# Hybrid attention and convolution block with seven-product matmuls on split fp32

A Trainium2 kernel in Tile, and a series of changes to it. Each change is traced through the code, then its result is given.

The kernel splits each fp32 operand into a high and a low part and multiplies them on the tensor engine in groups of two output column blocks. `mixed_product` walks an order of eight or sixteen pairs of 128-row blocks; an unmarked pair takes eight plain products, and a pair marked `*` or `+` takes seven products, four of them on precomputed combinations of the operand, which `s_of` looks up in `places` or in a list or dict of combination tiles. A group keeps four `"acc"` banks and four `"tmp"` helper banks in PSUM, which `on_helpers` and the loop over `QUARTERS` read out. Other work, such as convolution taps, norms and combinations, waits as closures in `later`, and `fill` emits a few of them from the left after each unit. Tile pools give out the slots and the framework orders all accesses.

## The inputs

The reference program's inputs, by name, type and shape:

~~~text
x: float32 [1, 256, 4096]
p: float32 [1, 1, 256, 256]
norm_in_g: float32 [1, 4096]
w_in: float32 [1, 4096, 14336]
rel_table: float32 [1, 16, 513]
w_dw: float32 [1, 31, 2048]
b_dw: float32 [1, 2048]
conv_ln_g: float32 [1, 2048]
conv_ln_b: float32 [1, 2048]
w_pw: float32 [1, 2048, 2048]
b_pw: float32 [1, 2048]
attn_out_g: float32 [1, 2048]
conv_out_g: float32 [1, 2048]
w_out: float32 [1, 4096, 4096]
ple_norm_g: float32 [1, 4096]
w_ple_gate: float32 [1, 4096, 4096]
b_ple_gate: float32 [1, 4096]
w_ple: float32 [1, 256, 4096]
final_g: float32 [4096]
~~~

## The kernel

This version passes the check below. Parts that the changes do not touch are left out, as marked.

~~~python
from collections import deque
from contextlib import ExitStack, contextmanager
from functools import partial
import concourse.bass as bass
import concourse.tile as tile
from concourse import mybir
from concourse.masks import make_identity
from concourse._compat import with_exitstack
F32 = mybir.dt.float32
F32R = mybir.dt.float32r
AF = mybir.ActivationFunctionType
ALU = mybir.AluOpType
AX = mybir.AxisListType
P = 128
NB = 512
KC = 2
WARM = (5, 3, 2)
EPS = 1e-6
NEG = -1e30
@with_exitstack
def hybrid_block(
    ctx: ExitStack,
# ... lines 23 to 43 left out
):
    nc = tc.nc
    _, T, D = x.shape
    NH = T // P
    AW = attn_out_g.shape[1]
    CW = conv_out_g.shape[1]
    H = rel_table.shape[1]
    HD = AW // H
    TAPS = w_dw.shape[1]
    PAD = TAPS - 1
    PLE = p.shape[3]
    KD = D // P
    KCW = CW // P
    GH = NB // HD
    MAXR = (rel_table.shape[2] - 1) // 2
    assert HD == P and NH == 2
    sides = [tc.nc.default_side, bass.opposite_side(tc.nc.default_side)]
    def pool(name, bufs, stack=ctx, side=0, **kw):
        return stack.enter_context(tc.tile_pool(name=name, bufs=bufs, side=sides[side], **kw))
# ... lines 63 to 73 left out
    def tmp_psum():
        return ps_tmp.tile([P, 512], F32, tag="tmp", name="tmp_ps")
    pin = tc.keep_in_program_order
    gin_rows = spool.tile([KD, P], F32, tag="s", name="gin_rows")
# ... lines 78 to 81 left out
    x_first = act.tile([P, NH, NB], F32, tag="act", name="xin")
    def two_columns(w, kb, col, apart):
        rows = w[kb * P : (kb + 1) * P, :]
        return bass.AP(
            tensor=rows.tensor, offset=rows.offset + col,
            ap=[list(rows.ap[0]), [apart, 2], [1, NB]],
        )
    w_first = [wpool.tile([P, 2, NB], F32, tag="w", name="wt") for _ in range(2)]
# ... lines 90 to 96 left out
    idle = spool.tile([P, NB], mybir.dt.bfloat16, tag="pT", name="idle")
    nc.vector.memset(idle, 0.0)
    idle_out = cpool.tile([P, 1], F32, name="idle_out")
    pin(nc.scalar.activation(idle_out, idle[:, :1], AF.Sigmoid))
    idle_ps = tmp_psum()
    def warm(n):
        for _ in range(n):
            pin(nc.tensor.matmul(idle_ps, idle[:, :P], idle, start=True, stop=True))
    warm(WARM[0])
    ident = cpool.tile([P, P], F32, name="ident")
    make_identity(nc, ident)
    mean_w = spool.tile([P, P], F32, name="mean_w", bufs=1)
    nc.gpsimd.memset(mean_w, 1.0 / CW)
    mhalf = cpool.tile([P, NH], F32, name="mhalf")
    nc.gpsimd.memset(mhalf, -0.5)
    def rsqrt(dst, src, n):
        nc.vector.tensor_scalar(dst, src, 1.0 / n, EPS, ALU.mult, ALU.add)
        nc.gpsimd.tensor_tensor(dst, dst, mhalf[:, : dst.shape[1]], ALU.pow)
# ... lines 115 to 117 left out
    g_in = cpool.tile([P, KD], F32, name="g_in")
    pin(nc.vector.tensor_copy(g_in, gin_ps[:, :KD]))
    def big_tile(pool=None):
        return (pool or big).tile([P, 4, 2, T], F32R, tag="big", name="big_t")
    def split_from_psum(dst, i, src, scale):
        hi, lo = dst[:, i, 0, :], dst[:, i, 1, :]
        return (
# ... lines 125 to 129 left out
    last_transpose = []
    def transposed(src, blocks, then=lambda ins: None):
        pt = tmp_psum()
        for i, b in enumerate(blocks):
# ... lines 134 to 144 left out
    def fill(n):
        for _ in range(min(n, len(later))):
            later.popleft()()
    def weight_parts(w, col, k0, kc, tiles=None):
        wt = wpool.tile([P, KC, NB], F32, tag="w", name="wt")
        nc.sync.dma_start(
            wt[:, :kc, :],
            w[k0 * P : (k0 + kc) * P, col : col + NB].rearrange("(k q) n -> q k n", q=P),
        )
        return parts_of(wt, kc, tiles)[0]
    def part_tiles():
        return [wpool.tile([P, KC, NB], F32R, tag=tag, name=tag, bufs=3) for tag in ("wh", "wl")]
    def parts_of(wt, kc, tiles=None):
        if tiles is None:
            tiles = part_tiles()
# ... lines 160 to 168 left out
    def high_and_minus(wt):
        wh = wpool.tile([P, KC, NB], F32R, tag="wh", name="wh", bufs=3)
        nc.scalar.copy(wh, wt)
        low = spool.tile([P, KC, NB], F32R, tag="stage", name="low")
        nc.scalar.activation(low, wh.bitcast(F32), AF.Identity, scale=-1.0)
        return wh, low
    recent = []
    @contextmanager
    def queued_behind(made):
        with ExitStack() as queued:
            for ins in made:
                queued.enter_context(tc.issue_after(ins.ins))
            yield
    def accumulate(acc, h, lhs, kb, wh, wl, k, kblocks, then=lambda ins: None):
        t, i = lhs[kb // 4], kb % 4
        xh = t[:, i, 0, h * P : (h + 1) * P]
# ... lines 185 to 193 left out
    def product(w, col, lhs, kblocks, pool=None, tag="acc", fills=2):
        acc = [
            (pool or ps_acc).tile([P, NB], F32, tag=tag, name=f"acc{h}") for h in range(NH)
        ]
        for k0 in range(0, kblocks, KC):
            kc = min(KC, kblocks - k0)
            wh, wl = weight_parts(w, col, k0, kc)
            for k in range(kc):
                for h in range(NH):
                    accumulate(acc[h], h, lhs, k0 + k, wh, wl, k, kblocks)
            fill(fills)
        return acc
    def sum_rows():
        return [spool.tile([P, NB], F32, tag="row", name="comb", bufs=3) for _ in range(2)]
    def combined_parts(dst, at, s, a, a01, a11, g, then=lambda ins: None, at_places=None):
        a00, a10 = a[:, :P], a[:, P:]
        s3, s5, s2, s4 = (s[:, i * P : (i + 1) * P] for i in range(4))
# ... lines 211 to 226 left out
        return split
    def combine(dst, at, pts, g):
        a, s = sum_rows()
        nc.scalar.activation(a[:, :T], pts[0], AF.Identity, scale=g[:, :1])
        combined_parts(dst, at, s, a[:, :T], pts[1][:, :P], pts[1][:, P:], g[:, 1:2])()
    def combine_again(dst, at, t, i, rows, then=lambda ins: None, at_places=None):
        a, s = rows
        then(
            nc.vector.tensor_tensor(
                a.rearrange("q (i t) -> q i t", t=T), t[:, i : i + 2, 0, :].bitcast(F32),
                t[:, i : i + 2, 1, :].bitcast(F32), ALU.add,
            )
        )
        return combined_parts(
            dst, at, s, a[:, :T], a[:, T : T + P], a[:, T + P :], 1.0, then, at_places
        )
    def comb_tile(combs, n_kept=0):
        if len(combs) < D // NB // 2 - 1 + n_kept:
            combs.append(big_tile(more))
        else:
            combs.append(keep.tile([P, 4, 2, T], F32R, tag="comb", name="comb_t"))
    def operand(src, g, c, tiles, combs, pool=None, combined=True):
        t = big_tile(pool)
        if c % 2 == 0:
            comb_tile(combs)
        for pair in range(2):
# ... lines 253 to 256 left out
            if pair == 0 and combined:
                combine(combs[c // 2], 2 * (c % 2), pts, g[:, :2])
        tiles.append(t)
    def pair_parts(src):
        tiles = [upool.tile([P, 2, NB], F32R, tag=tag, name=tag) for tag in ("uh", "ul")]
        return parts_of(src, 2, tiles)[0]
    def units(text):
        return [
            (int(u.rstrip("*+-")), "".join(f for f in "*+" if f in u), "-" in u)
            for u in text.split()
        ]
    dense = units("1 0* 3 2* 5 4* 6* 7 8* 9 10* 11 12* 14* 13 15")
    denser = units("1 0* 3 2* 5 4* 13* 7- 6*- 8* 10*- 9 12* 14* 11 15")
    first = units("0 1 3 5 7 9 11 13 15 2* 8 4* 10 6* 12 14")
    early = units("1 3 5 0+ 7 9 2+ 11 13 4+ 15 8 6+ 10 12 14")
    early_five = units("1 3 5 0+ 7 9 2+ 11 4* 13 6+ 15 8* 10 12 14")
    early_six = units("1 3 5 0+ 7 2* 9 4+ 11 6* 13 8+ 15 10* 12 14")
    early_seven = units("1 3 5 0+ 7 2* 9 4+ 11 6* 13 8+ 10* 15 12* 14")
    early_fills = (5, 6, 1, 5, 6, 1, 5, 6, 1, 5, 6, 1, 2, 5, 5, 4)
    six_fills = (6, 6, 1, 5, 1, 5, 1, 5, 1, 5, 1, 5, 1, 6, 7, 7)
    seven_fills = (6, 6, 1, 5, 1, 5, 1, 5, 1, 5, 1, 2, 5, 2, 5, 7)
    norm = units("1 3 5 7 9 11 0+ 13 2* 15 4+ 8 6* 10 12 14")
    norm_fills = (7, 8, 8, 8, 6, 4, 2, 3, 2, 3, 2, 2, 0, 6, 5, 5)
    final = units("1 0* 3 2* 5 4* 6* 7 8* 9 10* 12* 11 13 14 15")
    late = units("1 3 5 7 9 11 13 15 0* 2 4* 6 8* 10* 12 14")
    def spare_places(tiles):
        return [[t[:, 0, q, P:] for q in range(2)] for t in tiles]
    places = {}
    def combine_into_places(pair, tiles):
        rows = sum_rows()
        places[pair] = spare_places(tiles[:4])
        t, i = tiles[pair // 2], pair % 2 * 2
        combine_again(None, None, t, i, rows, at_places=places[pair])()
    def mixed_product(
        w, col, lhs, comb, order, on_helpers, ahead=None, fills=(0,), on_begin=None, apart=NB,
        left=(), begin=None, after_sevens=lambda: None,
    ):
        c = [[ps_acc.tile([P, NB], F32, tag="acc", name=f"acc{h}{j}") for j in range(2)] for h in range(NH)]
        helper = {}
        begun, ends = set(), {}
        n_left = len(left) // 2
        for n, (_, seven, _) in enumerate(order[: len(order) - n_left]):
            for name in ("P1", "P5", "P6", "P7", "P2", "P3", "P4") if seven else ("P2", "P3", "P4", "X"):
                ends[name] = n
        banks = {"P2": c[0][0], "P3": c[0][1], "P4": c[1][0], "X": c[1][1]}
        made, held = [], []
        def add_left(h, js, out=None, cols=slice(None)):
            for m in range(0, len(held), 2):
                for j in js:
                    dst = c[h][j] if out is None else out[:, cols]
                    for i, (kb, (wh, wl)) in enumerate(held[m : m + 2]):
                        xh, xl = block(kb, h)
                        for kind, (a, b) in enumerate(((xh, wh), (xl, wh), (xh, wl))):
# ... lines 310 to 315 left out
                            )
        def add(name, x, w2, n, final, kinds=range(3), then=lambda ins: None):
            for kind in kinds:
                a, b = ((x[0], w2[0]), (x[1], w2[0]), (x[0], w2[1]))[kind]
                made.append(
                    nc.tensor.matmul(
                        banks[name], a, b, start=name not in begun,
                        stop=final and ends[name] == n and kind == 2 and not (left and name in "P2 P3 P4"),
                    )
                )
                begun.add(name)
                then(made[-1])
        def block(kb, h):
            t = lhs[kb // 4]
            return [t[:, kb % 4, q, h * P : (h + 1) * P] for q in range(2)]
        def add_plain(n, k, wh, wl, **kw):
            pair = order[n][0]
            for j in range(2):
                for h in range(NH):
                    name = (("P2", "P3"), ("P4", "X"))[h][j]
                    add(name, block(2 * pair + k, h), (wh[:, j], wl[:, j]), n, k == 1, **kw)
        waiting = []
        def add_waiting(n):
            while waiting and waiting[0][0] <= n:
                waiting.pop(0)[1]()
        sums = {}
        def sums_ahead(n):
            for m in range(n, min(n + 3, len(order))):
                if order[m][1] != "+" or m in sums:
                    continue
                ua = sums[m] = upool.tile([P, 2, NB], F32, tag="u", name="ua")
                rows = w[2 * order[m][0] * P : (2 * order[m][0] + 1) * P, :]
                step = P * rows.ap[0][0]
                def columns(first, step):
                    return bass.AP(
                        tensor=rows.tensor, offset=rows.offset + first,
                        ap=[list(rows.ap[0]), [step, 2], [1, NB]],
                    )
# ... lines 354 to 361 left out
        for n, (pair, seven, by_dma) in enumerate(order):
# ... lines 363 to 367 left out
            for k in range(2):
                wt = wpool.tile([P, 2, NB], F32, tag="w", name="wt")
# ... lines 370 to 381 left out
            if not seven:
                add_plain(n, 0, *parts_of(wts[0], 2)[0])
                if by_dma:
# ... lines 385 to 388 left out
                    add_plain(n, 1, wh, low, kinds=range(2))
                    waiting.append((n + 1, partial(add_plain, n, 1, wh, low, kinds=(2,))))
                else:
                    add_plain(n, 1, *parts_of(wts[1], 2)[0])
                add_waiting(n)
                fill(fills[n % len(fills)])
                continue
            begins = not helper
            if begins:
                for name in ("P1", "P5", "P7", "P6"):
                    helper[name] = ps_tmp.tile([P, NB], F32, tag="tmp", name=f"acc_{name}")
# ... lines 400 to 406 left out
            else:
                ua = ub = upool.tile([P, 2, NB], F32, tag="u", name="ua")
                plus(ua[:, 0], w0[:, 0], w0[:, 1])
                plus(ua[:, 1], w0[:, 1], w1[:, 1])
            with queued_behind(before if seven == "+" else ()):
                uah, ual = pair_parts(ua)
            if by_dma:
                w1h, w1l = high_and_minus(w1)
                nc.gpsimd.dma_start(
                    w1l, two_columns(w, 2 * pair + 1, col, apart), accum_op=ALU.add
                )
            else:
                w1h, w1l = parts_of(w1, 2)[0]
            if seven == "*" and not sums:
                ub = upool.tile([P, 2, NB], F32, tag="u", name="ub")
            plus(ub[:, 0], ua[:, 0], w1[:, 1])
            plus(ub[:, 1], ub[:, 0], w1[:, 0])
            ubh, ubl = pair_parts(ub)
            first = len(made)
            def s_of(i):
                if pair in places:
                    return places[pair][i]
                t, at = comb[pair] if isinstance(comb, dict) else (comb[pair // 4], pair % 4)
                return [t[:, at + i // 2, q, (i % 2) * P : (i % 2 + 1) * P] for q in range(2)]
            k0, k1 = 2 * pair, 2 * pair + 1
            add("P1", block(k0, 0), (w0h[:, 0], w0l[:, 0]), n, True)
            add("P5", s_of(1), (uah[:, 0], ual[:, 0]), n, True)
            add("P7", s_of(0), (uah[:, 1], ual[:, 1]), n, True)
            for name, x, j in (("P2", block(k1, 0), 0), ("P3", s_of(3), 1)):
                part = partial(add, name, x, (w1h[:, j], w1l[:, j]), n, True)
                part(kinds=range(2 if by_dma else 3))
                if by_dma:
                    waiting.append((n + 1, partial(part, kinds=(2,))))
            add("P6", s_of(2), (ubh[:, 0], ubl[:, 0]), n, True)
            add("P4", block(k1, 1), (ubh[:, 1], ubl[:, 1]), n, True)
            add_waiting(n)
            if begins and on_begin:
                on_begin()
            if begins:
                tc.add_manual_dep(
# ... lines 447 to 450 left out
            if n == last_seven:
                on_helpers(helper)
                after_sevens()
            fill(fills[n % len(fills)])
        after.close()
        return (c, add_left) if left else c
    tt, stt = nc.vector.tensor_tensor, nc.vector.scalar_tensor_tensor
    QUARTERS = ((0, 0), (1, 0), (0, 1), (1, 1))
    def helper_sums(helper, z):
        nc.scalar.copy(z[1][0], helper["P1"])
        tt(z[1][0], helper["P6"], z[1][0], ALU.add)
        tt(z[0][1], helper["P5"], z[1][0], ALU.add)
        tt(z[1][0], helper["P7"], z[1][0], ALU.add)
        tt(z[1][1], helper["P5"], z[1][0], ALU.add)
    def sum_tiles(*homes):
        homes = homes or (dict(tag="stage"),) * 2
        t = [spool.tile([P, NH, NB], F32, name="z", **kw) for kw in homes]
        return t, [[t[j][:, h] for j in range(2)] for h in range(NH)]
    def scaled_pair(w, col, apart, order, r, fills, homes=(), **kw):
        t, z = [], []
        def on_helpers(helper):
            for dst, src in zip((t, z), sum_tiles(*homes)):
                dst.extend(src)
            nc.scalar.activation(z[0][0], helper["P1"], AF.Identity, scale=r[:, :1])
            helper_sums(helper, z)
            for h, j in QUARTERS[1:]:
                nc.scalar.activation(z[h][j], z[h][j], AF.Identity, scale=r[:, h : h + 1])
        c = mixed_product(w, col, xT, xS, order, on_helpers, fills=fills, apart=apart, **kw)
        for h, j in QUARTERS:
            stt(
                z[h][j], c[h][j], r[:, h : h + 1], z[h][j],
                ALU.mult, ALU.subtract if j else ALU.add,
            )
        return t
    def square_sum(dst, src, scale=1.0):
        junk = spool.tile([P, NB], mybir.dt.bfloat16, tag="junk", name="junk", bufs=1)
        to = junk.rearrange("q (g d) -> q g d", d=src.shape[2]) if len(src.shape) == 3 else junk[:, : src.shape[1]]
        return nc.scalar.activation(to, src, AF.Square, scale=scale, accum_out=dst)
    def rstd_of(partial, n, name):
        r = cpool.tile([P, partial.shape[1]], F32, name=name)
        nc.vector.tensor_reduce(r, partial, AX.X, ALU.add)
        rsqrt(r, r, n)
        return r
    ssq_x = cpool.tile([P, NH, D // NB], F32, name="ssq_x")
    xT = []
    xS = {}
    for c in range(0, 4, 2):
        if c:
            t = upool.tile([P, 4, 2, T], F32R, tag="big", name="big_t", bufs=1)
        else:
            t = keep.tile([P, 4, 2, T], F32R, tag="comb", name="comb_t")
        xS.update({2 * c: (t, 0), 2 * c + 2: (t, 2)})
    r_x = cpool.tile([P, NH], F32, name="r_x")
    def combinations(c, then=lambda ins: None):
        rest = []
        def begin():
            rows = spool.tile([P, 2, NB], F32, tag="stage", name="comb")
            rest.append(
                combine_again(*xS[2 * c], xT[c], 0, (rows[:, 0], rows[:, 1]), then)
            )
        return begin, lambda: rest.pop()()
    def first_pairs(add):
        xin, weights, made = [x_first], [w_first], {}
        n_x = D // NB
        def load(n):
            weights.append([])
            for k in range(2):
                t = wpool.tile([P, 2, NB], F32, tag="w", name="wt")
                pin(nc.sync.dma_start(t, two_columns(w_in0, 2 * first[n][0] + k, o_a, o_g - o_a)))
                weights[n].append(t)
            if n < n_x:
                t = act.tile([P, NH, NB], F32, tag="act", name="xin")
# ... lines 523 to 525 left out
        def parts(n, k):
            made[n, k], both = parts_of(weights[n][k], 2)
            for ins in both:
                pin(ins)
        def high(k, cols=slice(0, 2)):
            pin(nc.vector.tensor_copy(made[0, k][0][:, cols], w_first[k][:, cols]))
        def low(k):
            wh, wl = made[0, k]
            pin(nc.vector.tensor_tensor(wl, w_first[k], wh.bitcast(F32), ALU.subtract))
        def operands(c, *banks):
            pts = [zip(blocks, transposed(xin[c], blocks, then=pin)) for blocks in banks]
            for b, pt in (one for turn in zip(*pts) for one in turn):
                both = split_from_psum(xT[c], b, pt, g_in[:, 4 * c + b : 4 * c + b + 1])
                last[:] = [*(pin(i) for i in both), *last_transpose]
        def products(n, k, *kinds):
            for kind in kinds or (range(3),):
                add(n, k, *made[n, k], kinds=kind, then=pin)
# ... lines 543 to 563 left out
        for n in range(1, n_x + 1):
# ... lines 565 to 578 left out
            if n < n_x:
                xT.append(big_tile())
                operands(n, (0, 1), (2, 3))
                parts(n + 1, 1)
            if n == n_x - 1:
                behind[:] = last
            products(n, 1, *split)
        nc.vector.tensor_reduce(r_x, ssq_x, AX.X, ALU.add)
        rsqrt(r_x, r_x, D)
        later.extend(combinations(0))
        return n_x + 1, behind
    rows = [(conv_ln_g, KCW), (conv_ln_b, KCW), (b_dw, KCW), (attn_out_g, AW // P),
            (conv_out_g, KCW), (ple_norm_g, KD)]
    n_rows = sum(n for _, n in rows)
    at = [sum(n for _, n in rows[:i]) for i in range(len(rows))]
    prm_rows = spool.tile([n_rows, P], F32, tag="s", name="prm_rows")
    DWC = 4
    DWR = TAPS * KCW // DWC
    dw_rows = spool.tile([DWR, DWC, P], F32, tag="hd", name="dw_rows", bufs=5)
    taps = w_dw[0].rearrange("t (b j q) -> (t b) j q", j=DWC, q=P)
    parameter_loads = [
        (prm_rows[r0 : r0 + n, :], src[0].rearrange("(k q) -> k q", q=P))
        for (src, n), r0 in zip(rows, at)
    ] + [
        (dw_rows[lo:hi], taps[lo:hi])
        for lo, hi in ((0, DWR // 32 * 32), (DWR // 32 * 32, DWR))
    ]
    prm = cpool.tile([P, n_rows], F32, name="prm")
    ln_g, ln_b, bdw, ga, gc, gp = (prm[:, a : a + n] for a, (_, n) in zip(at, rows))
    dw = spool.tile([P, KCW, TAPS], F32, name="dw", bufs=1)
    def parameters(then):
# ... lines 610 to 620 left out
        then(
            nc.vector.tensor_copy(
                dw.rearrange("q (b j) t -> q j t b", j=DWC),
                dps[:, : DWC * DWR].rearrange("q (j t b) -> q j t b", j=DWC, t=TAPS),
            )
        )
    conv = []
    def conv_tap(cv, uT, i, b, k):
        if k == PAD:
            nc.vector.tensor_scalar(
                cv[:, i, :], uT[:, i, :], dw[:, b, k : k + 1], bdw[:, b : b + 1], ALU.mult, ALU.add
            )
        else:
            nc.vector.scalar_tensor_tensor(
                cv[:, i, PAD - k :], uT[:, i, : T + k - PAD], dw[:, b, k : k + 1],
                cv[:, i, PAD - k :], ALU.mult, ALU.add,
            )
    def comb_place(where, tag, **kw):
        return where.tile([P, 2, 2, T], F32R, tag=tag, name="comb_x", **kw), 0
    def more_combinations(pair):
        if pair in (7, 9, 11):
            c = (pair + 1) // 2
            xS[2 * c] = comb_place(act, "act") if c < 6 else comb_place(spool, "hd", bufs=5)
            later.extendleft(reversed(combinations(c)))
    def glu_conv(c):
        if c == 0:
            sg, gate = scaled_pair(
                w_in0, o_a, o_g - o_a, first, r_x, (1,), begin=first_pairs
            )
        else:
            sg, gate = scaled_pair(
                w_in0, o_a + c * NB, o_g - o_a,
                *((early, r_x, early_fills) if c == 1 else (early_seven, r_x, seven_fills)),
                ahead=more_combinations if c == 2 else None,
            )
        for h in range(NH):
            nc.scalar.activation(gate[:, h, :], gate[:, h, :], AF.Sigmoid)
            tt(sg[:, h, :], sg[:, h, :], gate[:, h, :], ALU.mult)
        uT = spool.tile([P, 4, T], F32, tag="hd", name="uT", bufs=5)
        for pair in range(2):
            pt = tmp_psum()
            for i in range(2):
                for h in range(NH):
                    b = 2 * pair + i
                    nc.tensor.transpose(
                        pt[:, i * T + h * P : i * T + (h + 1) * P],
                        sg[:, h, b * P : (b + 1) * P],
                        ident,
                    )
            nc.scalar.copy(
                uT[:, 2 * pair : 2 * pair + 2, :], pt.rearrange("q (i t) -> q i t", t=T)
            )
        cv = act.tile([P, 4, T], F32, tag="act", name="cv")
        for i in range(4):
            for k in reversed(range(TAPS)):
                later.append(partial(conv_tap, cv, uT, i, 4 * c + i, k))
        conv.append(cv)
    uS = []
    def layer_norm_swish():
        add = nc.vector.tensor_tensor
        st = {}
        def fold(s):
            add(s[:, :2, :], s[:, :2, :], s[:, 2:, :], ALU.add)
            add(s[:, 0, :], s[:, 0, :], s[:, 1, :], ALU.add)
            return s[:, 0, :]
        def stat(key, m, scale=1.0):
            st[key] = cpool.tile([P, T], F32, tag="ln_stat", name=key)
            nc.scalar.activation(st[key], m, AF.Identity, scale=scale)
        def mean(s):
            m = tmp_psum()
            nc.tensor.matmul(m[:, :T], mean_w, fold(s), start=True, stop=True)
            stat("mu", m[:, :T])
        def total(c):
            if c == 0:
                st["s"] = hd_tile("lnsum")
                add(st["s"], conv[0], conv[1], ALU.add)
            elif c > 1:
                add(st["s"], st["s"], conv[c], ALU.add)
        def center(c, i):
            cv = conv[c]
            nc.vector.tensor_tensor(cv[:, i, :], cv[:, i, :], st["mu"], ALU.subtract)
        def square(c):
            s = hd_tile("sq")
            nc.scalar.activation(s, conv[c], AF.Square)
            if c == 0:
                st["q"] = s
            else:
                add(st["q"], st["q"], s, ALU.add)
        def variance(s):
# ... lines 710 to 716 left out
            st["r"] = cpool.tile([P, NH], F32, name="r_ln")
# ... lines 718 to 725 left out
        def swish(c, i):
            cv, b = conv[c], 4 * c + i
            nc.vector.tensor_tensor(cv[:, i, :], cv[:, i, :], st["rs"], ALU.mult)
            nc.scalar.activation(
                cv[:, i, :], cv[:, i, :], AF.Silu,
                scale=ln_g[:, b : b + 1], bias=ln_b[:, b : b + 1],
            )
# ... lines 733 to 756 left out
    ssq_a = cpool.tile([P, NH, AW // NB], F32, name="ssq_a")
# ... lines 758 to 772 left out
    def attention(g):
        qT, kT, v, bias = qs[g], ks.pop(g), vs.pop(g), biases.pop(g)
        y = qT.rearrange("q g (h d) -> q h g d", h=NH)
        for hd in range(GH):
            sp = tmp_psum()
            nc.tensor.matmul(sp[:, :P], qT[:, hd, :P], kT[:, hd, :P], start=True, stop=True)
            nc.tensor.matmul(sp[:, P : P + T], qT[:, hd, P:], kT[:, hd, :], start=True, stop=True)
            s = spool.tile([P, P + T], F32, tag="s", name="s")
            nm = spool.tile([P, NH], F32, tag="nm", name="nm")
            den = spool.tile([P, NH], F32, tag="den", name="den")
            for h, (lo, hi) in enumerate(((0, P), (P, P + T))):
                n = hi - lo
                nc.vector.scalar_tensor_tensor(
                    s[:, lo:hi], sp[:, lo:hi], HD ** -0.5, bias[:, hd, n - 1 :: -1],
                    ALU.mult, ALU.add,
                )
                nc.vector.tensor_reduce(nm[:, h : h + 1], s[:, lo:hi], AX.X, ALU.max, negate=True)
                nc.scalar.activation(
                    s[:, lo:hi], s[:, lo:hi], AF.Exp, bias=nm[:, h : h + 1],
                    accum_out=den[:, h : h + 1],
                )
            nc.vector.reciprocal(den, den)
            pt = tmp_psum()
            for j in range(3):
                nc.tensor.transpose(pt[:, j * P : (j + 1) * P], s[:, j * P : (j + 1) * P], ident)
            pT = spool.tile([P, 3 * P], F32, tag="pT", name="pT")
            nc.scalar.copy(pT, pt[:, : 3 * P])
            o = tmp_psum()
            vc = slice(hd * HD, (hd + 1) * HD)
            nc.tensor.matmul(o[:, :HD], pT[:, :P], v[:, 0, vc], start=True, stop=True)
            nc.tensor.matmul(o[:, HD : 2 * HD], pT[:, P : 2 * P], v[:, 0, vc], start=True, stop=False)
            nc.tensor.matmul(o[:, HD : 2 * HD], pT[:, 2 * P :], v[:, 1, vc], start=False, stop=True)
            for h in range(NH):
                nc.scalar.activation(
                    y[:, h, hd], o[:, h * HD : (h + 1) * HD], AF.Identity, scale=den[:, h : h + 1]
                )
        for h in range(NH):
            square_sum(ssq_a[:, h, g : g + 1], y[:, h])
        y_a.append(y)
    qs, ks, vs, biases = {}, {}, {}, {}
    def hd_tile(name):
        return spool.tile([P, GH, T], F32, tag="hd", name=name, bufs=5)
    def load_bias(g):
        bias = biases[g] = hd_tile("bias")
        span = 2 * MAXR + 1
        nc.sync.dma_start(
            bias,
            bass.AP(
                tensor=rel_table.tensor,
                offset=rel_table.offset + g * GH * span + MAXR + P - (T - 1),
                ap=[[1, P], [span, GH], [1, T]],
            ),
        )
        nc.gpsimd.memset(bias[: P // 2, :, : P // 2], NEG)
    home = dict(tag="hd", bufs=5)
    def queries_of(g, st):
        qs[g] = act.tile([P, GH, T], F32, tag="act", name="qT")
        to_heads(st, qs[g])
    def keys_of(g, st):
        ks[g] = hd_tile("kT")
        to_heads(st, ks[g])
    def heads(*parts, order=None, fills=early_fills, **kw):
        cols = [o + g * NB for o, g in parts]
        tiles = scaled_pair(
            w_in0, cols[0], cols[1] - cols[0], order or early, r_x, fills,
            homes=[home if o == o_v else dict(tag="stage") for o, _ in parts], **kw
        )
        for (o, g), t in zip(parts, tiles):
            if o == o_v:
                vs[g] = t
            else:
                (queries_of if o == o_q else keys_of)(g, t)
    def open_late():
        nonlocal more
        first_sums.close()
        more = pool("more", 4)
    n_g = H // GH
    assert n_g == CW // NB == 4
    glu_conv(0)
    glu_conv(1)
    load_bias(0)
    heads((o_q, 0), (o_k, 0))
    heads((o_v, 0), (o_v, 1))
    attention(0)
    glu_conv(2)
    load_bias(1)
    heads((o_q, 1), (o_k, 1))
    attention(1)
    glu_conv(3)
    moved = comb_place(spool, "hd", bufs=5)
    nc.scalar.copy(moved[0], xS[10][0])
    xS[10] = moved
    load_bias(2)
    heads((o_q, 2), (o_k, 2))
    heads((o_q, 3), (o_v, 2), order=early_six, fills=six_fills)
    attention(2)
    layer_norm_swish()
    load_bias(3)
    heads((o_k, 3), (o_v, 3), order=norm, fills=norm_fills, after_sevens=open_late)
    attention(3)
    r_a = rstd_of(ssq_a, AW, "r_a")
    def broadcast_row(src, n0, n, **kw):
        kw = kw or dict(tag="row", bufs=3)
        t = spool.tile([P, n], F32, name="row", **kw)
        nc.sync.dma_start(
            t, bass.AP(tensor=src.tensor, offset=src.offset + n0, ap=[[0, P], [1, n]])
        )
        return t
    fill(len(later))
    point = units("1 3 4 5 0* 6 2* 7"), units("0 1 2 3 4 5 6 7")
    uC = {}
    for c in range(2):
        uC[2 * c] = act.tile([P, 2, 2, T], F32R, tag="act", name="comb_u"), 0
        scratch = spool.tile([P, 2, NB], F32, tag="stage", name="comb")
# ... lines 887 to 890 left out
    ssq_c = cpool.tile([P, NH, CW // NB], F32, name="ssq_c")
    for c0, order in zip(range(0, CW // NB, 2), point):
# ... lines 893 to 895 left out
        def y_tiles():
            ys.extend(act.tile([P, NH, NB], F32, tag="act", name="y_c") for _ in range(2))
        def on_helpers(helper):
            y_tiles()
            z.extend([ys[j][:, h, :] for j in range(2)] for h in range(NH))
            tt(z[0][0], helper["P1"], rows[0], ALU.add)
            helper_sums(helper, z)
            for h, j in QUARTERS[1:]:
                tt(z[h][j], z[h][j], rows[j], ALU.subtract if j else ALU.add)
        acc = mixed_product(w_pw[0], c0 * NB, uS, uC, order, on_helpers)
        if not z:
            y_tiles()
        for h, j in QUARTERS:
            y = ys[j][:, h, :]
            if z:
                tt(y, acc[h][j], y, ALU.subtract if j else ALU.add)
            else:
                tt(y, acc[h][j], rows[j], ALU.add)
            square_sum(ssq_c[:, h, c0 + j : c0 + j + 1], y)
        y_c.extend(ys)
    nc.scalar.activation(idle_out, ssq_c[:, 0, 1:2], AF.Silu)
    r_c = rstd_of(ssq_c, CW, "r_c")
    xS = [xS[0][0]]
    for c in range(2, D // NB):
        if c % 2 == 0:
            comb_tile(xS, 1)
        combine_again(xS[c // 2], 2 * (c % 2), xT[c], 0, sum_rows())()
    combine_into_places(13, xT)
    def gated(ys, c0, col, r_y, order, ahead):
        z = []
        def on_helpers(helper):
            z.extend(sum_tiles()[1])
            nc.scalar.copy(z[0][0], helper["P1"])
            helper_sums(helper, z)
        acc = mixed_product(w_in0, col + c0 * NB, xT, xS, order, on_helpers, ahead=ahead, fills=(2,))
        for h, j in QUARTERS:
            zz, y = z[h][j], ys[c0 + j][:, h]
            tt(zz, acc[h][j], zz, ALU.subtract if j else ALU.add)
            nc.scalar.activation(zz, zz, AF.Silu, scale=r_x[:, h : h + 1])
            if len(y.shape) == 3:
                zz = zz.rearrange("q (g d) -> q g d", d=HD)
            later.append(partial(stt, y, y, r_y[:, h : h + 1], zz, ALU.mult, ALU.mult))
    def before_last(make):
        return lambda pair: make(0) if pair == dense[-1][0] else None
    yT, yS = [], []
    def y_ahead(pair):
        while len(yT) < min(pair // 2 + 2, D // NB):
            c = len(yT)
            if c == D // NB - 2:
                fill(len(later))
            y, g, at = (y_a[c], ga, 4 * c) if c < len(y_a) else (y_c[c - len(y_a)], gc, 4 * (c - len(y_a)))
            operand(
                y, g[:, at : at + 4], c, yT, yS, None if c else more, combined=c < D // NB - 1
            )
        if pair == late[9][0]:
            rest = []
            later.append(
                lambda: rest.append(combine_again(yS[-1], 2, yT[-1], 0, sum_rows()))
            )
            later.append(lambda: rest.pop()())
    for ys, o_z, r_y in ((y_a, o_za, r_a), (y_c, o_zc, r_c)):
        for c0 in range(0, len(ys), 2):
            last = ys is y_c and c0 + 2 == len(ys)
            gated(
                ys, c0, o_z, r_y, denser,
                before_last(y_ahead) if last else None,
            )
    hs, hT, hS = [], [], []
    pT = []
    def embedding():
        pin = spool.tile([P, NH, PLE], F32, tag="row", name="pin", bufs=3)
        nc.sync.dma_start(pin, p[0, 0].rearrange("(h q) n -> q h n", q=P))
        pT.append(big_tile(more))
        for b, pt in enumerate(transposed(pin, range(PLE // P))):
            split_from_psum(pT[0], b, pt, 1.0)
    def h_ahead(pair):
        while len(hT) < min(pair // 2 + 2, D // NB):
            c = len(hT)
            operand(hs[c], gp[:, 4 * c : 4 * c + 4], c, hT, hS)
            if len(hT) == D // NB:
                embedding()
    ssq_h = cpool.tile([P, NH, D // NB], F32, name="ssq_h")
    for c0 in range(0, D // NB, 2):
        for j in range(2):
            hc = act.tile([P, NH, NB], F32, tag="act", name="hc")
            c = c0 + j
            nc.sync.dma_start(
                hc, x[0, :, c * NB : (c + 1) * NB].rearrange("(h q) n -> q h n", q=P)
            )
            hs.append(hc)
        def on_helpers(helper):
            _, z = sum_tiles()
            h00, h01, h10, h11 = (hs[c0 + j][:, h, :] for h in range(NH) for j in range(2))
            tt(h00, helper["P1"], h00, ALU.add)
            helper_sums(helper, z)
            tt(h01, h01, z[0][1], ALU.subtract)
            tt(h10, h10, z[1][0], ALU.add)
            tt(h11, h11, z[1][1], ALU.subtract)
        acc = mixed_product(
            w_out[0], c0 * NB, yT, yS, denser if c0 else late, on_helpers,
            ahead=y_ahead if c0 == 0 else before_last(h_ahead) if c0 + 2 == D // NB else None,
            fills=(2,),
        )
        for h, j in QUARTERS:
            hc = hs[c0 + j][:, h, :]
            tt(hc, acc[h][j], hc, ALU.add)
            later.append(partial(square_sum, ssq_h[:, h, c0 + j : c0 + j + 1], hc))
        if c0 == 0:
            combine_into_places(13, yT)
    fill(len(later))
    r_h = rstd_of(ssq_h, D, "r_h")
    n_f = D // NB
    ssq_f = cpool.tile([P, NH, n_f + 2], F32, name="ssq_f")
    nc.vector.memset(ssq_f[:, :, :1], EPS)
    square_f = partial(square_sum, scale=D ** -0.5)
    def gated_pair(c0, order, ahead):
        z, rows, fgs = [], [], []
        def on_begin():
            rows.extend(broadcast_row(b_ple_gate, (c0 + j) * NB, NB) for j in range(2))
        def on_helpers(helper):
            z.extend(sum_tiles()[1])
            stt(z[0][0], helper["P1"], r_h[:, :1], rows[0], ALU.mult, ALU.add)
            helper_sums(helper, z)
            for h, j in QUARTERS[1:]:
                zz = z[h][j]
                stt(
                    zz, zz, r_h[:, h : h + 1], rows[j],
                    ALU.mult, ALU.subtract if j else ALU.add,
                )
            fgs.extend(broadcast_row(final_g, (c0 + j) * NB, NB) for j in range(2))
        acc = mixed_product(
            w_ple_gate[0], c0 * NB, hT, hS, order, on_helpers, ahead=ahead, fills=(4,),
            on_begin=on_begin,
        )
        pacc = [
            product(w_ple[0], (c0 + j) * NB, pT, PLE // P, pool=ps_tmp, tag="tmp", fills=0)
            for j in range(2)
        ]
        squares, weights = [], []
        for h, j in QUARTERS:
            gt, hc = z[h][j], hs[c0 + j][:, h, :]
            stt(gt, acc[h][j], r_h[:, h : h + 1], gt, ALU.mult, ALU.subtract if j else ALU.add)
            nc.scalar.activation(gt, gt, AF.Sigmoid)
            later.append(partial(tt, gt, pacc[j][h], gt, ALU.mult))
            later.append(partial(nc.gpsimd.dma_start, hc, gt, accum_op=ALU.add))
            squares.append(partial(square_f, ssq_f[:, h, 1 + c0 + j : 2 + c0 + j], hc))
            weights.append(partial(tt, hc, hc, fgs[j], ALU.mult))
        later.extend(squares + weights)
    for c0 in range(0, n_f - 2, 2):
        gated_pair(c0, dense if c0 else late, None if c0 else h_ahead)
    c0 = n_f - 2
    _, z = sum_tiles()
    def kept():
        t = big_tile(more).rearrange("q a b t -> q (a b t)")
        return [
            t[:, i * 2 * NB : (i + 1) * 2 * NB].rearrange("q (j n) -> q j n", n=NB)
            for i in range(2)
        ]
    rows, fgs = [], []
    def on_begin():
        rows.extend(broadcast_row(b_ple_gate, (c0 + j) * NB, NB) for j in range(2))
    def scaled(h, j):
        zz = z[h][j]
        return stt(zz, zz, r_h[:, h : h + 1], rows[j], ALU.mult, ALU.subtract if j else ALU.add)
    def on_helpers(helper):
        stt(z[0][0], helper["P1"], r_h[:, :1], rows[0], ALU.mult, ALU.add)
        helper_sums(helper, z)
        fgs.extend(broadcast_row(final_g, (c0 + j) * NB, NB) for j in range(2))
# ... lines 1064 to 1069 left out
    for j in range(2):
        wt = wpool.tile([P, 2, NB], F32, tag="w", name="wt")
# ... lines 1072 to 1075 left out
    def embedded(h, j):
        pacc = ps_tmp.tile([P, NB], F32, tag="tmp", name="pacc")
        for k in range(PLE // P):
            accumulate(pacc, h, pT, k, *w_p[j], k, PLE // P, then=pin)
        return pacc
    def gate(h, j, a, op, cols=slice(0, NB)):
        gt = z[h][j][:, cols]
        pin(stt(gt, a, r_h[:, h : h + 1], gt, ALU.mult, op))
        pin(nc.scalar.activation(gt, gt, AF.Sigmoid))
    def add_gated(h, j, pacc, at, cols=slice(0, NB)):
        gt, hc = z[h][j][:, cols], hs[c0 + j][:, h, cols]
        pin(tt(gt, pacc[:, cols], gt, ALU.mult))
        pin(tt(hc, hc, gt, ALU.add))
        return partial(square_f, ssq_f[:, h, at : at + 1], hc)
    def weigh(h, j):
        pin(tt(z[h][j], hs[c0 + j][:, h, :], fgs[j], ALU.mult))
    end = cpool.tile([P, 2, NH], F32, name="end")
    def sum_of(h, at):
        s = end[:, 0, h : h + 1]
        pin(nc.vector.tensor_reduce(s, ssq_f[:, h, :at], AX.X, ALU.add))
        return s
    def rstd_with(h, s, at):
        r = end[:, 1, h : h + 1]
        pin(tt(r, ssq_f[:, h, at : at + 1], s, ALU.add))
        nc.gpsimd.tensor_tensor(r, r, mhalf[:, :1], ALU.pow)
        return r
# ... lines 1102 to 1128 left out
    for i, cols in enumerate(halves):
        part = ps_acc.tile([P, NB], F32, tag="acc", name="part")
# ... lines 1131 to 1143 left out
_INS = ['x', 'p', 'norm_in_g', 'w_in', 'rel_table', 'w_dw', 'b_dw', 'conv_ln_g', 'conv_ln_b',
        'w_pw', 'b_pw', 'attn_out_g', 'conv_out_g', 'w_out', 'ple_norm_g', 'w_ple_gate',
        'b_ple_gate', 'w_ple', 'final_g']
_OUTS = [((1, 256, 4096), 'float32')]
def kernel(**inputs):
# ... lines 1149 to 1155 left out
    for name in _INS:
        a = _np.ascontiguousarray(inputs[name])
        arrays[f"in_{name}_dram"] = a
        args.append(nc.dram_tensor(f"in_{name}_dram", a.shape, _mybir.dt.from_np(a.dtype), kind="ExternalInput").ap())
    for i, (shape, dtype) in enumerate(_OUTS):
        dt = _mybir.dt.from_np(_np.dtype(dtype))
        args.append(nc.dram_tensor(f"out_{i}_dram", shape, dt, kind="ExternalOutput").ap())
# ... lines 1163 to 1168 left out
~~~

## The check

Each version is built for the chip and then run in the instruction-level simulator with its race detector on. The run must end, and the outputs must be finite and agree with the reference within bounds. A version can fail by a data race (a PSUM bank conflict among them), a semaphore race, a deadlock, NaN or inf, wrong values, a read of memory that it has not written, or a refusal by the build. The simulator fills memory that was never written with NaN and refuses most reads of bytes that still belong to an earlier tile. Tile gives a tile its slot at its first write; tiles of one tag take their slots in the order in which the code first writes them, while other ready work may be reordered; a deadlock over slots is found when the kernel is built.

## Change 1, to the kernel above

~~~diff
--- before.py
+++ after.py
@@ -1031,16 +1031,16 @@
             product(w_ple[0], (c0 + j) * NB, pT, PLE // P, pool=ps_tmp, tag="tmp", fills=0)
             for j in range(2)
         ]
-        squares, weights = [], []
+        todo = []
         for h, j in QUARTERS:
             gt, hc = z[h][j], hs[c0 + j][:, h, :]
             stt(gt, acc[h][j], r_h[:, h : h + 1], gt, ALU.mult, ALU.subtract if j else ALU.add)
             nc.scalar.activation(gt, gt, AF.Sigmoid)
             later.append(partial(tt, gt, pacc[j][h], gt, ALU.mult))
-            later.append(partial(nc.gpsimd.dma_start, hc, gt, accum_op=ALU.add))
-            squares.append(partial(square_f, ssq_f[:, h, 1 + c0 + j : 2 + c0 + j], hc))
-            weights.append(partial(tt, hc, hc, fgs[j], ALU.mult))
-        later.extend(squares + weights)
+            todo.append(partial(tt, hc, hc, gt, ALU.add))
+            todo.append(partial(square_f, ssq_f[:, h, 1 + c0 + j : 2 + c0 + j], hc))
+            todo.append(partial(tt, hc, hc, fgs[j], ALU.mult))
+        later.extend(todo)
     for c0 in range(0, n_f - 2, 2):
         gated_pair(c0, dense if c0 else late, None if c0 else h_ahead)
     c0 = n_f - 2
~~~

The change replaces the accumulating `nc.gpsimd.dma_start` in `gated_pair` with a `tt` add and queues add, square and weighting quarter by quarter through `todo`. Two things are to be checked: whether each `hc` is added to after its `gt` product, squared next and weighted last, and whether `z` and `fgs` keep their `"stage"` and `"row"` slots until those queued readers are emitted, without blocking the next group.

Four closures `tt(gt, pacc[j][h], gt, ALU.mult)` enter `later` first, then `todo` with add, square and weighting for each quarter. `fill` takes them with `popleft`, so each `hc` meets them in that order. Tile tracks the shared bytes: the add reads the finished `gt`, `square_f` reads the sum, and the weighting overwrites `hc` after the square has read it. The add takes the same two fp32 operands that the DMA took.

The queue holds sixteen closures, and `fills=(4,)` emits them by index 3 of the following `gated_pair`. Number 14 is the last reader of `z` and number 16 the last of `fgs`. The next `z` and `fgs` are written in `on_helpers` at `14*`, index 13 of `dense`.

At index 1 `on_begin` wants two of the three `"row"` slots. One is free; the second waits for `fgs[0]`, whose readers are closures 7 and 10. These need only `gt`, `pacc` and `hc`, and no queued closure reads a tile of the next group, so every slot comes back.

Verdict: it passes the check.

Result: the version passed the check.

## Change 2, on top of change 1

~~~diff
--- before.py
+++ after.py
@@ -269,12 +269,14 @@
     denser = units("1 0* 3 2* 5 4* 13* 7- 6*- 8* 10*- 9 12* 14* 11 15")
     first = units("0 1 3 5 7 9 11 13 15 2* 8 4* 10 6* 12 14")
     early = units("1 3 5 0+ 7 9 2+ 11 13 4+ 15 8 6+ 10 12 14")
-    early_five = units("1 3 5 0+ 7 9 2+ 11 4* 13 6+ 15 8* 10 12 14")
+    early_five = units("1 3 5 0+ 7 9 2+ 11 8* 13 4+ 15 10 6+ 12 14")
     early_six = units("1 3 5 0+ 7 2* 9 4+ 11 6* 13 8+ 15 10* 12 14")
     early_seven = units("1 3 5 0+ 7 2* 9 4+ 11 6* 13 8+ 10* 15 12* 14")
+    five_fills = (5, 6, 1, 4, 6, 1, 5, 1, 5, 1, 4, 6, 1, 2, 5, 5)
+    third_fills = (6, 6, 4, 5, 5, 4, 5, 4, 5, 4, 5, 4, 5, 4, 6, 6)
     early_fills = (5, 6, 1, 5, 6, 1, 5, 6, 1, 5, 6, 1, 2, 5, 5, 4)
     six_fills = (6, 6, 1, 5, 1, 5, 1, 5, 1, 5, 1, 5, 1, 6, 7, 7)
-    seven_fills = (6, 6, 1, 5, 1, 5, 1, 5, 1, 5, 1, 2, 5, 2, 5, 7)
+    seven_fills = (6, 6, 1, 5, 1, 5, 1, 5, 3, 5, 1, 2, 5, 2, 5, 7)
     norm = units("1 3 5 7 9 11 0+ 13 2* 15 4+ 8 6* 10 12 14")
     norm_fills = (7, 8, 8, 8, 6, 4, 2, 3, 2, 3, 2, 2, 0, 6, 5, 5)
     final = units("1 0* 3 2* 5 4* 6* 7 8* 9 10* 12* 11 13 14 15")
@@ -282,11 +284,12 @@
     def spare_places(tiles):
         return [[t[:, 0, q, P:] for q in range(2)] for t in tiles]
     places = {}
+    def combination_in_places(pair, tiles, rows, homes):
+        places[pair] = homes
+        t, i = tiles[pair // 2], pair % 2 * 2
+        return combine_again(None, None, t, i, rows, at_places=homes)
     def combine_into_places(pair, tiles):
-        rows = sum_rows()
-        places[pair] = spare_places(tiles[:4])
-        t, i = tiles[pair // 2], pair % 2 * 2
-        combine_again(None, None, t, i, rows, at_places=places[pair])()
+        combination_in_places(pair, tiles, sum_rows(), spare_places(tiles[:4]))()
     def mixed_product(
         w, col, lhs, comb, order, on_helpers, ahead=None, fills=(0,), on_begin=None, apart=NB,
         left=(), begin=None, after_sevens=lambda: None,
@@ -509,6 +512,14 @@
                 combine_again(*xS[2 * c], xT[c], 0, (rows[:, 0], rows[:, 1]), then)
             )
         return begin, lambda: rest.pop()()
+    def early_places():
+        rest = []
+        def begin():
+            rows = spool.tile([P, 2, NB], F32, tag="stage", name="comb")
+            two = spool.tile([P, 2, 2, P], F32R, name="comb_p", bufs=1)
+            homes = spare_places(xT[:2]) + [[two[:, i, q] for q in range(2)] for i in range(2)]
+            rest.append(combination_in_places(8, xT, (rows[:, 0], rows[:, 1]), homes))
+        return begin, lambda: rest.pop()()
     def first_pairs(add):
         xin, weights, made = [x_first], [w_first], {}
         n_x = D // NB
@@ -586,6 +597,7 @@
         nc.vector.tensor_reduce(r_x, ssq_x, AX.X, ALU.add)
         rsqrt(r_x, r_x, D)
         later.extend(combinations(0))
+        later.extend(early_places())
         return n_x + 1, behind
     rows = [(conv_ln_g, KCW), (conv_ln_b, KCW), (b_dw, KCW), (attn_out_g, AW // P),
             (conv_out_g, KCW), (ple_norm_g, KD)]
@@ -627,21 +639,28 @@
     conv = []
     def conv_tap(cv, uT, i, b, k):
         if k == PAD:
-            nc.vector.tensor_scalar(
-                cv[:, i, :], uT[:, i, :], dw[:, b, k : k + 1], bdw[:, b : b + 1], ALU.mult, ALU.add
+            nc.scalar.activation(
+                cv[:, i, :], uT[:, i, :], AF.Identity,
+                scale=dw[:, b, k : k + 1], bias=bdw[:, b : b + 1],
             )
         else:
             nc.vector.scalar_tensor_tensor(
                 cv[:, i, PAD - k :], uT[:, i, : T + k - PAD], dw[:, b, k : k + 1],
                 cv[:, i, PAD - k :], ALU.mult, ALU.add,
             )
-    def comb_place(where, tag, **kw):
-        return where.tile([P, 2, 2, T], F32R, tag=tag, name="comb_x", **kw), 0
-    def more_combinations(pair):
-        if pair in (7, 9, 11):
-            c = (pair + 1) // 2
-            xS[2 * c] = comb_place(act, "act") if c < 6 else comb_place(spool, "hd", bufs=5)
-            later.extendleft(reversed(combinations(c)))
+    def comb_place(where, tag):
+        return where.tile([P, 2, 2, T], F32R, tag=tag, name="comb_x"), 0
+    def more_combinations(at, new):
+        def ahead(pair):
+            if pair == at:
+                xS[new] = comb_place(act, "act")
+                later.extendleft(reversed(combinations(new // 2)))
+        return ahead
+    early_groups = {
+        1: (early_five, r_x, five_fills, None),
+        2: (early_six, r_x, third_fills, more_combinations(9, 10)),
+        3: (early_seven, r_x, seven_fills, more_combinations(11, 12)),
+    }
     def glu_conv(c):
         if c == 0:
             sg, gate = scaled_pair(
@@ -650,8 +669,7 @@
         else:
             sg, gate = scaled_pair(
                 w_in0, o_a + c * NB, o_g - o_a,
-                *((early, r_x, early_fills) if c == 1 else (early_seven, r_x, seven_fills)),
-                ahead=more_combinations if c == 2 else None,
+                *early_groups[c][:3], ahead=early_groups[c][3],
             )
         for h in range(NH):
             nc.scalar.activation(gate[:, h, :], gate[:, h, :], AF.Sigmoid)
@@ -851,17 +869,14 @@
     glu_conv(0)
     glu_conv(1)
     load_bias(0)
-    heads((o_q, 0), (o_k, 0))
-    heads((o_v, 0), (o_v, 1))
+    heads((o_q, 0), (o_k, 0), order=early_five, fills=five_fills)
+    heads((o_v, 0), (o_v, 1), order=early_five, fills=five_fills)
     attention(0)
     glu_conv(2)
     load_bias(1)
     heads((o_q, 1), (o_k, 1))
     attention(1)
     glu_conv(3)
-    moved = comb_place(spool, "hd", bufs=5)
-    nc.scalar.copy(moved[0], xS[10][0])
-    xS[10] = moved
     load_bias(2)
     heads((o_q, 2), (o_k, 2))
     heads((o_q, 3), (o_v, 2), order=early_six, fills=six_fills)
@@ -915,6 +930,7 @@
         y_c.extend(ys)
     nc.scalar.activation(idle_out, ssq_c[:, 0, 1:2], AF.Silu)
     r_c = rstd_of(ssq_c, CW, "r_c")
+    places.pop(8)
     xS = [xS[0][0]]
     for c in range(2, D // NB):
         if c % 2 == 0:
~~~

The change puts pair 8's combination in `places`, gives pairs 10 and 12 `act` tiles, revises early orders and fills, and moves the first convolution tap to `nc.scalar.activation`. Two things are to be checked: whether the halves of `xT[:2]` used as `homes` are never read as operands after being overwritten, and whether the combinations for pairs 8, 10 and 12 are emitted from `later` before `s_of` reads them.

The homes are `t[:, 0, q, P:]` of `xT[0]` and `xT[1]`, plus two places in `comb_p`. As an operand block such a half is read only by a plain unit of pair 0 or 2, through `block(2 * pair, 1)`; the combinations of these two pairs read it too. `first` has pair 0 plain, as the first of the `n_x + 1` = 9 units of `first_pairs`, which queues `early_places()` just before it returns; its pair 2 is `2*`. The `early` orders, `norm` and `denser` mark both pairs. `combinations(0)` is queued ahead, pair 2's combination must be there for `2*` at index 9 of `first`, before these closures are emitted, and the later rebuild of `xS` starts at `c` = 2 and keeps `xS[0][0]`.

Pair 8's two closures stand behind `combinations(0)` and ahead of every tap of `glu_conv(0)`. That group emits one closure after each of the first four of its last seven units, and `five_fills` emits 29 more before `8*`, index 8. For pair 10, unit 9 at index 6 puts two closures at the front; third_fills emits 4 or more per unit, and `10*` has index 13. For pair 12, unit 11 has index 8, `seven_fills` emits 3 there and 5 next, and `12*` has index 14.

`places.pop(8)` then hands `8*` of `denser` to the rebuilt list. The moved tap computes the same scale and bias.

Verdict: it passes the check.

Result: the version passed the check.

## Change 3, on top of change 2

~~~diff
--- before.py
+++ after.py
@@ -272,11 +272,12 @@
     early_five = units("1 3 5 0+ 7 9 2+ 11 8* 13 4+ 15 10 6+ 12 14")
     early_six = units("1 3 5 0+ 7 2* 9 4+ 11 6* 13 8+ 15 10* 12 14")
     early_seven = units("1 3 5 0+ 7 2* 9 4+ 11 6* 13 8+ 10* 15 12* 14")
-    five_fills = (5, 6, 1, 4, 6, 1, 5, 1, 5, 1, 4, 6, 1, 2, 5, 5)
-    third_fills = (6, 6, 4, 5, 5, 4, 5, 4, 5, 4, 5, 4, 5, 4, 6, 6)
+    third_seven = units("1 3 5 0+ 7 2* 9 4+ 11 6* 13- 8+ 10*- 15 12* 14")
+    five_fills = (5, 6, 1, 4, 5, 1, 4, 1, 4, 1, 4, 5, 1, 2, 4, 4)
     early_fills = (5, 6, 1, 5, 6, 1, 5, 6, 1, 5, 6, 1, 2, 5, 5, 4)
     six_fills = (6, 6, 1, 5, 1, 5, 1, 5, 1, 5, 1, 5, 1, 6, 7, 7)
-    seven_fills = (6, 6, 1, 5, 1, 5, 1, 5, 3, 5, 1, 2, 5, 2, 5, 7)
+    third_fills = (7, 7, 7, 4, 8, 4, 8, 4, 7, 4, 7, 4, 4, 7, 4, 8)
+    seven_fills = (6, 6, 1, 5, 1, 5, 1, 5, 1, 5, 1, 2, 5, 2, 5, 7)
     norm = units("1 3 5 7 9 11 0+ 13 2* 15 4+ 8 6* 10 12 14")
     norm_fills = (7, 8, 8, 8, 6, 4, 2, 3, 2, 3, 2, 2, 0, 6, 5, 5)
     final = units("1 0* 3 2* 5 4* 6* 7 8* 9 10* 12* 11 13 14 15")
@@ -284,12 +285,13 @@
     def spare_places(tiles):
         return [[t[:, 0, q, P:] for q in range(2)] for t in tiles]
     places = {}
-    def combination_in_places(pair, tiles, rows, homes):
-        places[pair] = homes
+    def combination_in_places(pair, tiles, rows):
+        places[pair] = spare_places(tiles[:4])
         t, i = tiles[pair // 2], pair % 2 * 2
-        return combine_again(None, None, t, i, rows, at_places=homes)
+        return combine_again(None, None, t, i, rows, at_places=places[pair])
     def combine_into_places(pair, tiles):
-        combination_in_places(pair, tiles, sum_rows(), spare_places(tiles[:4]))()
+        rows = sum_rows()
+        combination_in_places(pair, tiles, rows)()
     def mixed_product(
         w, col, lhs, comb, order, on_helpers, ahead=None, fills=(0,), on_begin=None, apart=NB,
         left=(), begin=None, after_sevens=lambda: None,
@@ -516,9 +518,7 @@
         rest = []
         def begin():
             rows = spool.tile([P, 2, NB], F32, tag="stage", name="comb")
-            two = spool.tile([P, 2, 2, P], F32R, name="comb_p", bufs=1)
-            homes = spare_places(xT[:2]) + [[two[:, i, q] for q in range(2)] for i in range(2)]
-            rest.append(combination_in_places(8, xT, (rows[:, 0], rows[:, 1]), homes))
+            rest.append(combination_in_places(8, xT, (rows[:, 0], rows[:, 1])))
         return begin, lambda: rest.pop()()
     def first_pairs(add):
         xin, weights, made = [x_first], [w_first], {}
@@ -650,17 +650,15 @@
             )
     def comb_place(where, tag):
         return where.tile([P, 2, 2, T], F32R, tag=tag, name="comb_x"), 0
-    def more_combinations(at, new):
-        def ahead(pair):
-            if pair == at:
-                xS[new] = comb_place(act, "act")
-                later.extendleft(reversed(combinations(new // 2)))
-        return ahead
-    early_groups = {
-        1: (early_five, r_x, five_fills, None),
-        2: (early_six, r_x, third_fills, more_combinations(9, 10)),
-        3: (early_seven, r_x, seven_fills, more_combinations(11, 12)),
-    }
+    def more_combinations(pair):
+        if pair in (9, 11):
+            c = (pair + 1) // 2
+            xS[2 * c] = comb_place(act, "act")
+            later.extendleft(reversed(combinations(c)))
+    early_groups = (
+        (early_five, r_x, five_fills), (third_seven, r_x, third_fills),
+        (early_seven, r_x, seven_fills),
+    )
     def glu_conv(c):
         if c == 0:
             sg, gate = scaled_pair(
@@ -669,7 +667,8 @@
         else:
             sg, gate = scaled_pair(
                 w_in0, o_a + c * NB, o_g - o_a,
-                *early_groups[c][:3], ahead=early_groups[c][3],
+                *(early_groups[c - 1]),
+                ahead=more_combinations if c == 2 else None,
             )
         for h in range(NH):
             nc.scalar.activation(gate[:, h, :], gate[:, h, :], AF.Sigmoid)
~~~

The change stores pair 8's combination in the spare halves of `xT[:4]` instead of `xT[:2]` and `comb_p`, uses `third_seven` in `glu_conv(2)`, prepares pairs 10 and 12 there, and retunes fills. Two things are to be checked: whether `xT[2]` and `xT[3]` hold their original values when `combine_again` reads them after `places.pop(8)`, and whether `"stage"` has slots for `low` beside the combination rows.

`combination_in_places(8, ...)` now stores the third and fourth combinations of pair 8 in `xT[2][:, 0, q, P:]` and `xT[3][:, 0, q, P:]`. These halves belong to blocks 8 and 12, the first blocks of pairs 4 and 6. The `early` orders and `norm` mark pairs 4 and 6, so their products never read the halves as operand blocks. `places.pop(8)` removes a dictionary entry and restores no bytes.

Next the loop `for c in range(2, D // NB)` runs `combine_again` on `xT[2]` and `xT[3]`. It adds `t[:, i : i + 2, 0, :]` and `t[:, i : i + 2, 1, :]` with `i` = 0, over all 256 columns, so the overwritten halves enter the sums. `xS[1]` then holds false combinations for pairs 4 and 6.

In `"stage"`, the rows for pairs 10 and 12 are queued at indices 6 and 8 of `third_seven`, where the fills are 8 and 7, so both are split before `13-` at index 10 writes its `low`. That place holds. Every `gated` group, however, feeds the false sums to `P5`, `P7`, `P3` and `P6` of `4*` and `6*-`, and the output is wrong.

Verdict: it gives wrong values.

Result: the version gave wrong values.

~~~text
output 0 (1, 256, 4096): relative error 3.377e-01 (under 2e-2 is asked for); farthest at (0, 138, 2109): -0.12138684093952179 for -2.7735867500305176
~~~

## Change 4, on top of change 2

~~~diff
--- before.py
+++ after.py
@@ -1008,7 +1008,7 @@
             tt(h10, h10, z[1][0], ALU.add)
             tt(h11, h11, z[1][1], ALU.subtract)
         acc = mixed_product(
-            w_out[0], c0 * NB, yT, yS, denser if c0 else late, on_helpers,
+            w_out[0], c0 * NB, yT, yS, dense if c0 else late, on_helpers,
             ahead=y_ahead if c0 == 0 else before_last(h_ahead) if c0 + 2 == D // NB else None,
             fills=(2,),
         )
@@ -1016,8 +1016,6 @@
             hc = hs[c0 + j][:, h, :]
             tt(hc, acc[h][j], hc, ALU.add)
             later.append(partial(square_sum, ssq_h[:, h, c0 + j : c0 + j + 1], hc))
-        if c0 == 0:
-            combine_into_places(13, yT)
     fill(len(later))
     r_h = rstd_of(ssq_h, D, "r_h")
     n_f = D // NB
@@ -1025,11 +1023,11 @@
     nc.vector.memset(ssq_f[:, :, :1], EPS)
     square_f = partial(square_sum, scale=D ** -0.5)
     def gated_pair(c0, order, ahead):
-        z, rows, fgs = [], [], []
+        _, z = sum_tiles()
+        rows, fgs = [], []
         def on_begin():
             rows.extend(broadcast_row(b_ple_gate, (c0 + j) * NB, NB) for j in range(2))
         def on_helpers(helper):
-            z.extend(sum_tiles()[1])
             stt(z[0][0], helper["P1"], r_h[:, :1], rows[0], ALU.mult, ALU.add)
             helper_sums(helper, z)
             for h, j in QUARTERS[1:]:
~~~

The change gives the later `w_out` groups the `dense` order, removes `combine_into_places(13, yT)`, and creates the `z` tiles of `gated_pair` before its `mixed_product`. Two things are to be checked: whether no unit run after the `gated` groups reads `places[13]`, which was written from `xT`, and whether `z` obtains its `"stage"` slots without waiting on a tile that cannot be released.

`13*` stands in `denser` alone, and `denser` is now used by `gated` alone. There the operand is `xT`, for which `combine_into_places(13, xT)` filled `places[13]`. `w_out` runs `late` and then `dense`, and the `gated_pair` groups do the same; 13 is unmarked in both, as in `final`. An unmarked unit reads its operand through `block`, and only the seven-product branch calls `s_of`. The views of `xT[:4]` therefore have their last readers in `gated`. No combination is laid into `yT` either, so the plain 2 and 6 of `late` read original halves.

`z` takes its `"stage"` slots at its first write, `stt(z[0][0], helper["P1"], ...)`, which remains in `on_helpers`, at index 13 of `late` and of `dense`. The `z` of `w_out` is read by the three `tt` calls of its own `on_helpers`. The previous `gated_pair` leaves sixteen closures, emitted four per unit by index 3, and they include the last reads of its `z`. Neither order has a unit marked `-`, so no `low` competes. Each holder is released without waiting for the new `z`.

Verdict: it passes the check.

Result: the version passed the check.

## Change 5, on top of change 1

~~~diff
--- before.py
+++ after.py
@@ -432,14 +432,10 @@
             add("P1", block(k0, 0), (w0h[:, 0], w0l[:, 0]), n, True)
             add("P5", s_of(1), (uah[:, 0], ual[:, 0]), n, True)
             add("P7", s_of(0), (uah[:, 1], ual[:, 1]), n, True)
-            for name, x, j in (("P2", block(k1, 0), 0), ("P3", s_of(3), 1)):
-                part = partial(add, name, x, (w1h[:, j], w1l[:, j]), n, True)
-                part(kinds=range(2 if by_dma else 3))
-                if by_dma:
-                    waiting.append((n + 1, partial(part, kinds=(2,))))
+            add("P2", block(k1, 0), (w1h[:, 0], w1l[:, 0]), n, True)
+            add("P3", s_of(3), (w1h[:, 1], w1l[:, 1]), n, True)
             add("P6", s_of(2), (ubh[:, 0], ubl[:, 0]), n, True)
             add("P4", block(k1, 1), (ubh[:, 1], ubl[:, 1]), n, True)
-            add_waiting(n)
             if begins and on_begin:
                 on_begin()
             if begins:
@@ -920,11 +916,9 @@
         if c % 2 == 0:
             comb_tile(xS, 1)
         combine_again(xS[c // 2], 2 * (c % 2), xT[c], 0, sum_rows())()
-    combine_into_places(13, xT)
     def gated(ys, c0, col, r_y, order, ahead):
-        z = []
+        _, z = sum_tiles()
         def on_helpers(helper):
-            z.extend(sum_tiles()[1])
             nc.scalar.copy(z[0][0], helper["P1"])
             helper_sums(helper, z)
         acc = mixed_product(w_in0, col + c0 * NB, xT, xS, order, on_helpers, ahead=ahead, fills=(2,))
@@ -957,7 +951,7 @@
         for c0 in range(0, len(ys), 2):
             last = ys is y_c and c0 + 2 == len(ys)
             gated(
-                ys, c0, o_z, r_y, denser,
+                ys, c0, o_z, r_y, dense,
                 before_last(y_ahead) if last else None,
             )
     hs, hT, hS = [], [], []
~~~

The change issues all kinds of `P2` and `P3` at once in seven-product units, drops their `add_waiting(n)`, gives `gated` the `dense` order, creates its `z` earlier, and removes `combine_into_places(13, xT)`. Two things are to be checked: whether the products deferred by `7-` are emitted before their banks are read and without blocking `wh` or `low` slots, and whether every `13*` finds its own operand's combination in `places[13]`.

Units marked `-` occur in `denser`, which now serves only the `w_out` groups with `c0` above 0. There `7-` has index 7 and queues kind 2 for index 8. The plain branch still calls `add_waiting(n)`, and the next plain unit is 9 at index 11, so the products are emitted there; `QUARTERS` reads the banks after index 15. Kind 2 reads `w2[1]`, the `low` tile, so `wh` is free after kinds 0 and 1. `sum_tiles` keeps two `"stage"` tiles live, so there are two slots or more: one stays with this `low`, and `6*-` and `10*-` use another in turn, since their `P2` and `P3` are issued whole within the unit.

`gated` and the later `gated_pair` groups run `dense`, where 13 is plain and `s_of` is not called for it. In `w_out`, `late` runs first, then `combine_into_places(13, yT)` stores the sums of `yT[6]`, and only then does `denser` read `13*` with `lhs` equal to `yT`. `denser` marks 0, 2, 4 and 6, so the overwritten halves are not operands.

The `z` of `gated` is created earlier, but its first write stays in `on_helpers`, so its slot order stands.

Verdict: it passes the check.

Result: the version passed the check.
